# A change to a kernel

A Trainium2 kernel in raw Bass. Each change is traced through the code before it is run; then its result is given, and at the end why.

## The inputs

From the reference program:

~~~python
D_MODEL = 1024
BATCH = 1
SEQ = 1024
DEPTH = 1
CHUNK = 64
HEAD_DIM = 64
A_Q_HEADS = 8
A_KV_HEADS = 2
A_GROUP = A_Q_HEADS // A_KV_HEADS
WINDOW = 128
WIN_CHUNKS = WINDOW // CHUNK
KEY_SPAN = WIN_CHUNKS * CHUNK
B_HEADS = 4
B_V_DIM = 2 * HEAD_DIM
Q_BLOCK = 128
D_FF = 4 * D_MODEL
PLE_DIM = 256
NUM_BUCKETS = 32
MAX_DISTANCE = 128
N_BIAS_HEADS = A_Q_HEADS + B_HEADS
A_Q_W = A_Q_HEADS * HEAD_DIM
A_KV_W = A_KV_HEADS * HEAD_DIM
B_QK_W = B_HEADS * 2 * HEAD_DIM
B_V_W = B_HEADS * B_V_DIM
IN_W = A_Q_W + 2 * A_KV_W + 2 * B_QK_W + B_V_W
MIX_W = A_Q_W + B_V_W
EPS = 1e-6
kernel_name = "hybrid_swa_sink_diffattn_block"
_drawn_inputs = setup_inputs
def setup_inputs(seed: int = 0) -> dict:
    key = jax.random.key(seed)
    ks = jax.random.split(key, 20)
    f32 = jnp.float32
    nrm = lambda k, shape, s: jax.random.normal(k, shape, f32) * s
    gain = lambda k, shape: 1.0 + 0.05 * jax.random.normal(k, shape, f32)
    return {
        "x": nrm(ks[0], (BATCH, SEQ, D_MODEL), 1.0),
        "p": nrm(ks[1], (DEPTH, BATCH, SEQ, PLE_DIM), 1.0),
        "attn_norm_g": gain(ks[2], (DEPTH, D_MODEL)),
        "w_in": nrm(ks[3], (DEPTH, D_MODEL, IN_W), D_MODEL ** -0.5),
        "rel_bias": nrm(ks[4], (NUM_BUCKETS, N_BIAS_HEADS), 0.5),
        "sinks": nrm(ks[5], (DEPTH, A_Q_HEADS), 1.0),
        "lam_q1": nrm(ks[6], (DEPTH, HEAD_DIM), 0.1),
        "lam_k1": nrm(ks[7], (DEPTH, HEAD_DIM), 0.1),
        "lam_q2": nrm(ks[8], (DEPTH, HEAD_DIM), 0.1),
        "lam_k2": nrm(ks[9], (DEPTH, HEAD_DIM), 0.1),
        "subln_g": gain(ks[10], (DEPTH, B_V_DIM)),
        "w_out": nrm(ks[11], (DEPTH, MIX_W, D_MODEL), MIX_W ** -0.5),
        "mlp_norm_g": gain(ks[12], (DEPTH, D_MODEL)),
        "w_up": nrm(ks[13], (DEPTH, D_MODEL, D_FF), D_MODEL ** -0.5),
        "w_down": nrm(ks[14], (DEPTH, D_FF, D_MODEL), D_FF ** -0.5),
        "ple_norm_g": gain(ks[15], (DEPTH, D_MODEL)),
        "w_ple_gate": nrm(ks[16], (DEPTH, D_MODEL, D_MODEL), D_MODEL ** -0.5),
        "w_ple_proj": nrm(ks[17], (DEPTH, PLE_DIM, D_MODEL), PLE_DIM ** -0.5),
        "final_norm_g": gain(ks[18], (D_MODEL,)),
    }
def setup_inputs(seed=0):
    import zlib
    import numpy as np
    out = dict(_drawn_inputs(seed))
    spreads = {}
    factors = {'sinks': 8.0, 'lam_q1': 104.816, 'lam_k2': 101.248, 'ple_norm_g': 23.09, 'lam_k1': 2.943}
    for name, (base, spread) in spreads.items():
        noise = np.random.default_rng([zlib.crc32(name.encode()), seed]).standard_normal(out[name].shape)
        drawn = base * np.exp(spread * noise) if base else spread * noise
        out[name] = __import__('jax').numpy.asarray(drawn.astype(out[name].dtype))
    for name, factor in factors.items():
        out[name] = (out[name] * factor).astype(out[name].dtype)
    return out
~~~

## The kernel

This version passes the check below. Parts that the changes do not touch are left out, as marked.

~~~python
from contextlib import ExitStack
import numpy as np
import concourse.bass as bass
from concourse import mybir
ALU = mybir.AluOpType
ACT = mybir.ActivationFunctionType
F32 = mybir.dt.float32
F32R = mybir.dt.float32r
AX_X = mybir.AxisListType.X
P = 128
T = 1024
D = 1024
DT = D // P
TT = T // P
HALF = T // 2
HD = 64
A_HEADS, A_KV, B_HEADS = 8, 2, 4
FF = 4096
CHUNKS = 4
PLE = 256
EPS = 1e-6
NEG = -1e30
LAM_INIT = 0.8 - 0.6 * 1.0
NBUCKET = 32
LINE = 384
VA, KA, VB, QA, QB, KB = 0, 1, 2, 6, 10, 14
V_TILES = (VA, VB, VB + 1, VB + 2, VB + 3)
N_IN = 18
# ... lines 29 to 32 left out
N_BLOCKS = GATE0 + DT
AU = 2 * TT
ORDER = (0, 7, 1, 6, 2, 5, 3, 4)
ROUNDS = [(qb + 4) // 4 for qb in ORDER]
Y_DVE, Y_ACT = (0, 2, 3, 5, 6, 7), (1, 4)
SPLIT = 5
BEFORE = [sum(ROUNDS[:k]) for k in range(TT)]
HEAD_ROUNDS = sum(ROUNDS)
# ... lines 41 to 54 left out
def build(nc, x, p, attn_norm_g, w_in, rel_bias, sinks, lam_q1, lam_k1, lam_q2, lam_k2, subln_g, w_out,
          mlp_norm_g, w_up, w_down, ple_norm_g, w_gate, w_ple, final_norm_g, onehot, out):
    ctx = ExitStack()
    with ctx:
        base = [(nc.sbuf_base + 63) // 64 * 64]
        def area(size):
            at = base[0]
            base[0] += size
            return at
        def at(name, shape, dtype, offset):
            return nc.alloc_sbuf_tensor_at(name, shape, dtype, offset=offset)
        def sem(name):
            return ctx.enter_context(nc.semaphore(name))
        KB_ = 1024
# ... lines 69 to 92 left out
        o_b = at("o_b", [P, 2 * T], F32, a_h + 20 * KB_)
        o_n = at("o_n", [P, T], F32, a_h + 28 * KB_)
# ... lines 95 to 99 left out
        o_a = at("o_a", [P, 512], F32, a_rstd)
# ... lines 101 to 108 left out
        def small(name, n, parts=P):
            return at(name, [parts, n], F32, area((4 * n + 31) // 32 * 32))
# ... lines 111 to 118 left out
        den, den_t, rden = small("den", 8), small("den_t", 8), small("rden", 8)
# ... lines 120 to 123 left out
        rs_b = small("rs_b", 8)
        mhalf, gb = small("mhalf", 8), small("gb", 1)
        assert base[0] <= nc.sbuf_usable_end, base[0] - nc.sbuf_usable_end
        ps = ctx.enter_context(nc.psum_tensor("ps", [P, 8 * 512], F32))
        def bank(b, n=1):
            return ps[:, 512 * b:512 * (b + n)]
        def y_banks(t):
            return bank((0, 4, 2)[t % 3], 2)
        def e_at(k, t):
            return T + t * T if k % 2 else t * HALF
        def s_at(k, t):
            return (2 + 2 * t) * 512 if k % 2 else t * 512
        h_save = nc.dram_tensor("h_save", [P, DT * T], F32).ap()
        line_rows = nc.dram_tensor("line_rows", [12 * P * LINE], F32).ap()
# ... lines 138 to 140 left out
        ps_free = sem("ps_free")
# ... lines 142 to 165 left out
        a_s, a_m, a_e, a_t, a_at, a_o, a_on, a_x, a_u_ok, a_r = (
            sem("a_s"), sem("a_m"), sem("a_e"), sem("a_t"), sem("a_at"), sem("a_o"), sem("a_on"), sem("a_x"),
            sem("a_u_ok"), sem("a_r"))
# ... lines 169 to 171 left out
        b_sq, b_ss, b_mean, b_rt = sem("b_sq"), sem("b_ss"), sem("b_mean"), sem("b_rt")
        b_on, b_x, b_hi = sem("b_on"), sem("b_x"), sem("b_hi")
# ... lines 174 to 186 left out
        def kview(w):
            return w.rearrange("(k p) n -> p k n", p=P)
# ... lines 189 to 192 left out
            def raw(s):
                return w_raw[:, s * D:(s + 1) * D].rearrange("p (k m) -> p k m", m=P)
            def load(b, s, src, wait=True):
                if wait:
                    sp.wait_ge(lo_done, b - 1)
                for k in range(0, DT, 4):
                    sp.dma_start(raw(s)[:, k:k + 4, :], src[:, k:k + 4, :]).then_inc(raw_full[s], 16)
            def load_qa(b, s):
                sp.wait_ge(lo_done, b - 1)
                for g in range(2):
                    c = (4 * g + b - QA) * HD
                    sp.dma_start(raw(s)[:, :, g * HD:(g + 1) * HD], win_v[:, :, c:c + HD]).then_inc(raw_full[s], 16)
            def rows(w, n):
                return w.rearrange("(j q) -> j q", q=P) if n > 1 else w.rearrange("(j q) -> j q", j=1)
# ... lines 207 to 264 left out
            def load_pw(j, s):
                sp.dma_start(pw_raw[:, 2 * s * P:(2 * s + 2) * P].rearrange("p (k m) -> p k m", m=P),
                             wple_v[:, :, bass.ds(j * P, P)]).then_inc(pw_full[s], 16)
# ... lines 268 to 283 left out
        def _(pool):
            def split_lo(b, s):
                pool.wait_ge(hi_done, b + 1)
                nc.gpsimd.tensor_tensor(w_lo[:, s * D:(s + 1) * D], w_raw[:, s * D:(s + 1) * D],
                                        w_hi[:, s * D:(s + 1) * D].bitcast(F32), ALU.subtract).then_inc(lo_done, 1)
# ... lines 289 to 302 left out
            def root(n):
                pool.wait_ge(mean_ok, n)
                nc.gpsimd.tensor_tensor(rs8[:, :], mean[:, :], mhalf[:, :], ALU.pow).then_inc(pow_ok, 1)
            root(1)
            with pool.Fori(1, KB // 2) as i:
                for s in range(2):
                    split_lo(2 * i + s, s)
            pool.wait_ge(x_ss, TT)
            nc.gpsimd.memset(qs[:, :], 0.0).then_inc(qs_zero, 1)
            pool.wait_ge(bias_in, 12 * 16)
            ba = bias_a[:, :].rearrange("p (i k) -> p i k", k=256)
            bb = bias_b[:, :].rearrange("p (i k) -> p i k", k=256)
            nc.gpsimd.memset(bb[0:64, :, 192:256], NEG).then_inc(bias_ok, 1)
            nc.gpsimd.memset(ba[0:64, :, 0:64], NEG).then_inc(bias_ok, 1)
            nc.gpsimd.memset(ba[0:64, :, 192:256], NEG).then_inc(bias_ok, 1)
            pool.wait_ge(bias_ok, 3)
            pool.wait_ge(qs_zero, 1)
            nc.gpsimd.memset(ba[64:128, :, 0:128], NEG).then_inc(bias_ok, 1)
            pool.wait_ge(bias_ok, 4)
            pool.wait_ge(ps_free, QB)
            q3 = qkv[:, :].rearrange("p (j t) -> p j t", t=T)
            qs3 = qs[:, :].rearrange("p (j t) -> p j t", t=P)
            def stage_a(i, more=True):
                for g in range(2):
                    if more:
                        pool.wait_ge(a_s, 2 * i - 1 + g)
                        pool.wait_ge(qs_ok, 2 * i + g)
                    elif g:
                        pool.wait_ge(qs_ok, 1)
                    nc.gpsimd.tensor_copy(qs3[g * HD:(g + 1) * HD, 4 * g:4 * g + 4, :],
                                          q3[g * HD:(g + 1) * HD, QA:QA + 4, bass.ds(i * P, P)]).then_inc(qs_ok, 1)
            stage_a(0, more=False)
            pool.wait_ge(qs_ok, 2)
# ... lines 336 to 338 left out
            with pool.Fori(1, TT) as i:
                stage_a(i)
            def stage_b(hh, k, reuse=True):
                u = TT * hh + k
                if reuse:
                    pool.wait_ge(a_s, AU + 2 * (u - 4) + 2)
                for t in range(2):
                    pool.wait_ge(qs_ok, AU + 2 * u + t)
                    nc.gpsimd.tensor_copy(qs3[t * HD:(t + 1) * HD, 4 * t + k % 4, :],
                                          qkv[t * HD:(t + 1) * HD, bass.ds((QB + hh) * T + ORDER[k] * P, P)]
                                          ).then_inc(qs_ok, 1)
            def square_b(hh):
                pool.wait_ge(b_oc, TT * (hh + 1))
                nc.gpsimd.tensor_tensor(o_sq[:, :], o_b[:, bass.ds((hh % 2) * T, T)], o_b[:, bass.ds((hh % 2) * T, T)],
                                        ALU.mult).then_inc(b_sq, 1)
                pool.wait_ge(b_sq, hh + 1)
            def root_b(hh):
                pool.wait_ge(b_mean, hh + 1)
                nc.gpsimd.tensor_tensor(rs_b[:, :], ssq[:, :], mhalf[:, :], ALU.pow).then_inc(b_rt, 1)
                pool.wait_ge(b_rt, hh + 1)
            pool.wait_ge(a_s, 2 * TT)
            pool.wait_ge(ps_free, KB)
            for k in range(4):
                stage_b(0, k, reuse=False)
            for k in range(4, 8):
                stage_b(0, k)
            pool.wait_ge(qs_ok, AU + 2 * TT)
            for s in range(2):
                split_lo(OUT0 + s, s)
            with pool.Fori(0, B_HEADS - 1) as hh:
# ... lines 369 to 373 left out
                for k in range(6, 8):
                    stage_b(hh + 1, k)
            pool.wait_ge(qs_ok, AU + 2 * TT * B_HEADS)
            square_b(B_HEADS - 1)
            root_b(B_HEADS - 1)
            def square(b, j, n, clears):
                pool.wait_ge(ps_free, b + 1)
                pool.wait_ge(sq_ok, n + clears)
                hj = h[:, bass.ds(j * T, T)]
                nc.gpsimd.tensor_tensor(sqt[:, :], hj, hj, ALU.mult).then_inc(sq_t, 1)
                pool.wait_ge(sq_t, n + 1)
                nc.gpsimd.tensor_tensor(acc[:, :], acc[:, :], sqt[:, :], ALU.add).then_inc(sq_ok, 1)
            def clear_acc(stats):
                pool.wait_ge(stat, stats)
                nc.gpsimd.memset(acc[:, :], 0.0).then_inc(sq_ok, 1)
            pool.wait_ge(b_m, 2 * TT * B_HEADS)
            pool.wait_ge(a_s, AU + 2 * TT * B_HEADS)
            nc.gpsimd.memset(acc[:, :], 0.0).then_inc(sq_ok, 1)
            with pool.Fori(0, DT // 2) as i:
                for s in range(2):
                    split_lo(OUT0 + 2 * i + s + 2, s)
                    square(OUT0 + 2 * i + s, 2 * i + s, 2 * i + s, 1)
            def up(c):
                with pool.Fori(0, DT // 2) as i:
                    for s in range(2):
                        b = MLP0 + 2 * DT * c + 2 * i + s
                        split_lo(b + 2, s)
                        pool.wait_ge(ps_free, b + 1)
                        tj = temp[:, s * T:(s + 1) * T]
                        nc.gpsimd.tensor_tensor(tj, tj, tj, ALU.mult).then_inc(z_sq, 1)
            root(2)
            with pool.Fori(0, CHUNKS - 1) as c:
# ... lines 406 to 418 left out
            def split_pw_lo(j, s):
                pool.wait_ge(pw_hi, j + 1)
                w = slice(2 * s * P, (2 * s + 2) * P)
                nc.gpsimd.tensor_tensor(u_lo[:, 2 * T + 2 * s * P:2 * T + (2 * s + 2) * P], pw_raw[:, w],
                                        u_hi[:, 2 * T + 2 * s * P:2 * T + (2 * s + 2) * P].bitcast(F32),
                                        ALU.subtract).then_inc(pw_lo, 1)
# ... lines 425 to 434 left out
            for n, t in enumerate(Y_ACT):
                pool.wait_ge(y_act, n + 1)
                yt = y_out[:, t * D:(t + 1) * D]
                nc.gpsimd.tensor_tensor(yt, yt, g_fin[:, :], ALU.mult).then_inc(y_pool, 1)
        @block.scalar
        def _(act):
            def split_hi(b, s, wait=True):
                if wait:
                    act.wait_ge(blk_done, b - 1)
                act.wait_ge(raw_full[s], 16 * (b - s + 2))
                nc.scalar.copy(w_hi[:, s * D:(s + 1) * D], w_raw[:, s * D:(s + 1) * D]).then_inc(hi_done, 1)
            def take_rstd(n, bank_):
                act.wait_ge(rs_ps, n)
                nc.scalar.copy(rstd[:, :], bank(bank_, 2)).then_inc(rstd_ok, 1)
            def gain_hi(t):
                act.wait_ge(x_g, t + 1)
                s = t % 2
                nc.scalar.copy(u_hi[:, :].rearrange("p (j t) -> p j t", t=T)[:, :, t * P:(t + 1) * P],
                               temp[:, s * T:(s + 1) * T].rearrange("p (j t) -> p j t", t=P)).then_inc(x_hi, 1)
            for t in range(TT):
# ... lines 455 to 461 left out
                if 2 <= t < 4:
                    split_hi(t - 2, t - 2, wait=False)
            gain_hi(TT - 1)
            act.wait_ge(lam_p, 1)
# ... lines 466 to 471 left out
            for i, v in enumerate(V_TILES):
                act.wait_ge(v_tr, i + 1)
                nc.scalar.copy(qkv[:, v * T:(v + 1) * T], bank(4 + 2 * (i % 2), 2)).then_inc(v_cp, 1)
            split_hi(9, 1)
            with act.Fori(5, N_IN // 2) as i:
                for s in range(2):
                    split_hi(2 * i + s, s)
            def exp_a(i, g):
                act.wait_ge(a_m, 2 * i + g + 1)
                for j in range(4):
                    nc.scalar.activation(e_buf[:, g * T + j * 256:g * T + (j + 1) * 256],
                                         ps[:, g * T + j * 256:g * T + (j + 1) * 256], ACT.Exp,
                                         bias=nmax_k[:, 4 * g + j:4 * g + j + 1],
                                         accum_out=den[:, 4 * g + j:4 * g + j + 1])
                nc.scalar.activation(esink[:, 4 * g:4 * g + 4], dsink[:, 4 * g:4 * g + 4], ACT.Exp).then_inc(a_e, 1)
            def evac_a(i, g):
                act.wait_ge(a_t, 2 * i + g + 1)
                nc.scalar.copy(at_buf[:, g * T:(g + 1) * T], bank(4, 2)).then_inc(a_at, 1)
            exp_a(0, 0)
            with act.Fori(0, TT - 1) as i:
                evac_a(i, 0)
                exp_a(i, 1)
                evac_a(i, 1)
                exp_a(i + 1, 0)
            evac_a(TT - 1, 0)
            exp_a(TT - 1, 1)
            evac_a(TT - 1, 1)
            def exp_b(hh, k, t):
                n = (ORDER[k] + 1) * P
                act.wait_ge(b_m, 2 * (TT * hh + k) + t + 1)
                e, sc, s = e_at(k, t), s_at(k, t), 2 * (k % 2) + t
                nc.scalar.activation(e_buf[:, e:e + n], ps[:, sc:sc + n], ACT.Exp, bias=nmax[:, s:s + 1],
                                     accum_out=den_t[:, s:s + 1]).then_inc(a_e, 1)
            def evac_b(hh, k, r):
                n = (ORDER[k] + 1) * P
                act.wait_ge(b_t, HEAD_ROUNDS * hh + BEFORE[k] + r + 1)
                w = min(HALF, n - r * HALF)
                a = (k % 2) * HALF + r * HALF
                nc.scalar.copy(at_buf[:, a:a + w], ps[:, 6 * 512:6 * 512 + w]).then_inc(a_at, 1)
            def take_b(hh, k):
                s = 2 * (k % 4)
                act.wait_ge(b_o, TT * hh + k + 1)
                nc.scalar.activation(o_b[:, bass.ds((hh % 2) * T + ORDER[k] * P, P)], ps[:, 7 * 512:7 * 512 + P], ACT.Copy,
                                     scale=rden[:, s:s + 1]).then_inc(b_oc, 1)
            def head_hi(hh, r, bank_=7):
                act.wait_ge(b_x, 2 * hh + r + 1)
                nc.scalar.activation(u_hi[:, bass.ds((4 + hh) * T + r * HALF, HALF)], bank(bank_), ACT.Copy,
                                     scale=gb[:, 0:1]).then_inc(b_hi, 1)
            def step_b(hh, k, ahead=True, prev=None):
                h1, k1 = (hh, k + 1) if k < 7 else (hh + 1, 0)
                h2, k2 = (hh, k + 2) if k < 6 else (hh + 1, k - 6)
                evac_b(hh, k, 0)
                if prev is not None and k >= 3:
                    head_hi(prev, k - 3)
                if ahead or k < 7:
                    exp_b(h1, k1, 1)
                if ROUNDS[k] == 2:
                    evac_b(hh, k, 1)
                if ahead:
                    exp_b(h2, k2, 0)
                if k or prev is not None:
                    take_b(*((hh, k - 1) if k else (prev, TT - 1)))
# ... lines 534 to 549 left out
            def gained_hi(b, j, dst, g0, n):
                act.wait_ge(ps_free, b + 1)
                nc.scalar.activation(dst[:, bass.ds(j * T, T)], h[:, bass.ds(j * T, T)], ACT.Copy,
                                     scale=g_col[:, bass.ds(g0 + j, 1)]).then_inc(act_hi, 1)
# ... lines 554 to 557 left out
            def up_step(c, i, s):
                b = MLP0 + 2 * DT * c + 2 * i + s
                split_hi(b + 2, s)
                act.wait_ge(z_sq, DT * c + 2 * i + s + 1)
                nc.scalar.copy(u_hi[:, bass.ds((2 * i + s) * T, T)], temp[:, s * T:(s + 1) * T]).then_inc(z_hid, 1)
            def up(c, first=0):
                with act.Fori(first, DT // 2) as i:
                    for s in range(2):
                        up_step(c, i, s)
# ... lines 567 to 572 left out
            def down(c):
                with act.Fori(0, DT // 2) as i:
                    for s in range(2):
                        split_hi(MLP0 + 2 * DT * c + DT + 2 * i + s + 2, s)
# ... lines 577 to 586 left out
            def split_pw_hi(j, s, wait=True):
                if wait:
                    act.wait_ge(ple_done, j - 1)
                act.wait_ge(pw_full[s], 8 * (j - s + 2))
                nc.scalar.copy(u_hi[:, 2 * T + 2 * s * P:2 * T + (2 * s + 2) * P],
                               pw_raw[:, 2 * s * P:(2 * s + 2) * P]).then_inc(pw_hi, 1)
# ... lines 593 to 599 left out
            def sigmoid(n, s):
                act.wait_ge(gt_r, n + 1)
                tj = temp[:, s * T:(s + 1) * T]
                nc.scalar.activation(tj, tj, ACT.Sigmoid).then_inc(gt_s, 1)
# ... lines 604 to 620 left out
        def _(pe):
            def passes(wh, wl, xh, xl, k, pair, first, last):
                o = [bank(pair + i) for i in range(2)]
                x0 = [slice(k * T + i * HALF, k * T + (i + 1) * HALF) for i in range(2)]
                for n, (w, xx) in enumerate(((wh, xh), (wh, xl), (wl, xh))):
                    for i in range(2):
                        mm = nc.tensor.matmul(o[i], w, xx[:, x0[i]], start=(first and n == 0), stop=(last and n == 2))
                return mm
            def wblock(b, s, xh, xl, ready=None, base_=0, free=True, pair=None, hooks=None):
                pair = 2 * s if pair is None else pair
                pe.wait_ge(lo_done, b + 1)
                if free:
                    pe.wait_ge(ps_free, b - 1)
                for k in range(DT):
                    if hooks and k in hooks:
                        hooks[k]()
                    if ready is not None:
                        pe.wait_ge(ready, base_ + k + 1)
                    w0 = s * D + k * P
                    mm = passes(w_hi[:, w0:w0 + P], w_lo[:, w0:w0 + P], xh, xl, k, pair, k == 0, k == DT - 1)
                mm.then_inc(blk_done, 1)
            def half_block(s, half, ks):
                for k in ks:
                    w0 = s * D + k * P
                    wh, wl = w_hi[:, w0:w0 + P], w_lo[:, w0:w0 + P]
                    x0 = slice(k * T + half * HALF, k * T + (half + 1) * HALF)
                    for n, (w, xx) in enumerate(((wh, u_hi), (wh, u_lo), (wl, u_hi))):
                        mm = nc.tensor.matmul(bank(2 * s + half), w, xx[:, x0], start=(k == 0 and n == 0),
                                              stop=(k == DT - 1 and n == 2))
                return mm
            def spread(n, bank_):
                pe.wait_ge(diag_ok, n)
                for i in range(2):
                    mm = nc.tensor.matmul(bank(bank_ + i), ones[:, :], diag[:, i * HALF:(i + 1) * HALF],
                                          start=True, stop=True)
                mm.then_inc(rs_ps, 1)
# ... lines 657 to 659 left out
            def turn(t):
                pe.wait_ge(x_in[t], 16)
                if t >= 2:
                    pe.wait_ge(x_h, t - 1)
                pair = 4 + 2 * (t % 2)
                if t == 1:
                    pe.wait_ge(g_ok, 1)
                for j in range(DT):
                    mm = nc.tensor.transpose(ps[:, pair * 512 + j * P:pair * 512 + (j + 1) * P],
                                             x_raw[:, t * D + j * P:t * D + (j + 1) * P], ident[:, :])
                mm.then_inc(x_tr, 1)
# ... lines 671 to 687 left out
            def four_lines(n):
                for i in range(4 * n, 4 * n + 4):
                    pe.wait_ge(hw_ok, i + 1)
                    if n:
                        pe.wait_ge(ln_sb, i - 3)
                    o = (4 + i % 4) * 512
                    nc.tensor.matmul(ps[:, o:o + LINE], ones[0:NBUCKET, :], hotw[:, (i % 4) * LINE:(i % 4 + 1) * LINE],
                                     start=True, stop=True).then_inc(ln_ps, 1)
            def turn_v(i):
                v = V_TILES[i]
                if i == 0:
                    pe.wait_ge(ln_sb, 12)
                    pe.wait_ge(ps_free, VB + 4)
                if i >= 2:
                    pe.wait_ge(v_cp, i - 1)
                for t in range(TT):
                    o = (4 + 2 * (i % 2)) * 512 + t * P
                    mm = nc.tensor.transpose(ps[:, o:o + P], qkv[:, v * T + t * P:v * T + (t + 1) * P], ident[:, :])
                mm.then_inc(v_tr, 1)
# ... lines 707 to 712 left out
            with pe.Fori(4, N_IN // 2 - 1) as i:
                for s in range(2):
                    wblock(2 * i + s, s, u_hi, u_lo)
            def score_a(i, g, k0):
                pe.wait_ge(qs_ok, 2 * i + g + 1)
                if not isinstance(i, int) or i > 0:
                    pe.wait_ge(a_e, 2 * (i - 1) + g + 1)
                for j in range(4):
                    mm = nc.tensor.matmul(ps[:, g * T + j * 256:g * T + (j + 1) * 256],
                                          qs[:, (4 * g + j) * P:(4 * g + j + 1) * P],
                                          qkv[:, bass.ds(KA * T + k0, 256)], start=True, stop=True)
                mm.then_inc(a_s, 1)
            def trans_a(i, g):
                pe.wait_ge(a_e, 2 * i + g + 1)
                if not (isinstance(i, int) and i == 0 and g == 0):
                    pe.wait_ge(a_at, 2 * i + g)
                for j in range(4):
                    for kt in range(2):
                        o = 4 * 512 + (2 * j + kt) * P
                        e = g * T + j * 256 + kt * P
                        mm = nc.tensor.transpose(ps[:, o:o + P], e_buf[:, e:e + P], ident[:, :])
                mm.then_inc(a_t, 1)
            def pv_a(i, g, k0):
                pe.wait_ge(a_at, 2 * i + g + 1)
                if g == 0 and isinstance(i, int) and i == 0:
                    pe.wait_ge(ps_free, N_IN)
                elif g == 0:
                    pe.wait_ge(a_on, i)
                for j in range(4):
                    for kt in range(2):
                        o = 6 * 512 + (4 * g + j) * HD
                        mm = nc.tensor.matmul(ps[:, o:o + HD], at_buf[:, g * T + (2 * j + kt) * P:g * T + (2 * j + kt + 1) * P],
                                              qkv[:, bass.ds(VA * T + k0 + kt * P + g * HD, HD)],
                                              start=(kt == 0), stop=(kt == 1))
                mm.then_inc(a_o, 1)
            def out_a(i):
                pe.wait_ge(a_on, i + 1)
                for j in range(4):
                    mm = nc.tensor.transpose(ps[:, 7 * 512 + j * P:7 * 512 + (j + 1) * P],
                                             o_a[:, j * P:(j + 1) * P], ident[:, :])
                mm.then_inc(a_x, 1)
            def tile_a(i, k0, k1, prev=True, ahead=True, filler=None):
                for g in range(2):
                    if ahead:
                        score_a(i + 1, g, k1)
                    else:
                        score_b(0, 0, g)
                    trans_a(i, g)
                    if prev and g == 0:
                        out_a(i - 1)
                    pv_a(i, g, k0)
            def score_b(hh, k, t):
                u = TT * hh + k
                n = (ORDER[k] + 1) * P
                pe.wait_ge(qs_ok, AU + 2 * u + t + 1)
                if isinstance(hh, int) and hh == 0 and k < 2:
                    pe.wait_ge(a_e, 2 * TT - 1 + k)
                    if k:
                        pe.wait_ge(a_at, 2 * TT)
                else:
                    pe.wait_ge(a_e, AU + 2 * (u - 2) + t + 1)
                for c in range(0, n, HALF):
                    w = min(HALF, n - c)
                    q0, s0 = (4 * t + k % 4) * P, s_at(k, t) + c
                    mm = nc.tensor.matmul(ps[:, s0:s0 + w], qs[:, q0:q0 + P],
                                          qkv[:, bass.ds((KB + hh) * T + c, w)], start=True, stop=True)
                mm.then_inc(a_s, 1)
            def trans_b(hh, k, r):
                pe.wait_ge(b_a, TT * hh + k + 1)
                pe.wait_ge(a_at, AU + HEAD_ROUNDS * hh + BEFORE[k] + r)
                for n in range(4 * r, min(4 * r + 4, ORDER[k] + 1)):
                    o, e = 6 * 512 + (n - 4 * r) * P, e_at(k, 0) + n * P
                    mm = nc.tensor.transpose(ps[:, o:o + P], e_buf[:, e:e + P], ident[:, :])
                mm.then_inc(b_t, 1)
            def pv_b(hh, k):
                u = TT * hh + k
                pe.wait_ge(a_at, AU + HEAD_ROUNDS * hh + BEFORE[k] + ROUNDS[k])
                if not (isinstance(hh, int) and u == 0):
                    pe.wait_ge(b_oc, u)
                for n in range(ORDER[k] + 1):
                    a = (k % 2) * HALF + n * P
                    mm = nc.tensor.matmul(ps[:, 7 * 512:7 * 512 + P], at_buf[:, a:a + P],
                                          qkv[:, bass.ds((VB + hh) * T + n * P, P)], start=(n == 0),
                                          stop=(n == ORDER[k]))
                mm.then_inc(b_o, 1)
            def out_b(hh, r, bank_=7):
                pe.wait_ge(b_on, hh + 1)
                for n in range(4):
                    mm = nc.tensor.transpose(ps[:, bank_ * 512 + n * P:bank_ * 512 + (n + 1) * P],
                                             o_n[:, (4 * r + n) * P:(4 * r + n + 1) * P], ident[:, :])
                mm.then_inc(b_x, 1)
            def step_b(hh, k, ahead=True, prev=None):
                h2, k2 = (hh, k + 2) if k < 6 else (hh + 1, k - 6)
                if ahead:
                    score_b(h2, k2, 0)
                trans_b(hh, k, 0)
                if prev is not None and k >= 3:
                    pe.wait_ge(b_oc, TT * hh + k - 1)
                    out_b(prev, k - 3)
                if ahead:
                    score_b(h2, k2, 1)
                if ROUNDS[k] == 2:
                    trans_b(hh, k, 1)
                if prev is not None and k >= 3:
                    pe.wait_ge(a_u_ok, TT + 2 * prev + k - 2)
                if k or prev is not None:
                    pv_b(*((hh, k - 1) if k else (prev, TT - 1)))
            def first_scores():
                pe.wait_ge(ps_free, N_IN - 2)
                score_a(0, 0, 0)
                score_a(0, 1, 0)
            pe.wait_ge(v_cp, len(V_TILES))
            wblock(N_IN - 2, 0, u_hi, u_lo, pair=4, hooks={2: first_scores})
            wblock(N_IN - 1, 1, u_hi, u_lo, pair=6)
            pe.wait_ge(ps_free, N_IN - 1)
            tile_a(0, 0, 0, prev=False)
            with pe.Fori(1, TT - 1) as i:
                tile_a(i, (i - 1) * P, i * P)
            tile_a(TT - 1, (TT - 2) * P, None, ahead=False)
            out_a(TT - 1)
            for t in range(2):
                score_b(0, 1, t)
            pe.wait_ge(a_u_ok, TT)
            for k in range(SPLIT):
                step_b(0, k)
            with pe.Fori(0, B_HEADS - 1) as hh:
                for k in range(SPLIT, TT):
                    step_b(hh, k)
# ... lines 841 to 845 left out
            def last_head():
                pe.wait_ge(b_oc, TT * B_HEADS)
                out_b(B_HEADS - 1, 0)
                pe.wait_ge(a_at, AU + HEAD_ROUNDS * B_HEADS)
                out_b(B_HEADS - 1, 1, 6)
            pe.wait_ge(a_u_ok, TT + 2 * B_HEADS - 2)
            pe.wait_ge(a_e, AU + 2 * TT * B_HEADS)
            wblock(OUT0, 0, u_hi, u_lo,
                   hooks={5: last_head, 7: lambda: pe.wait_ge(a_u_ok, TT + 2 * B_HEADS)})
            wblock(OUT0 + 1, 1, u_hi, u_lo)
            with pe.Fori(1, DT // 2) as i:
                for s in range(2):
                    wblock(OUT0 + 2 * i + s, s, u_hi, u_lo)
            def sums(n, bank_, last=None):
                pe.wait_ge(sq_ok, (DT + 1) * n - (last is not None))
                for t in range(TT):
                    o = bank_ * 512 + t
                    mm = nc.tensor.matmul(ps[:, o:o + 1], acc[:, t * P:(t + 1) * P], ones[:, 0:1], start=True,
                                          stop=last is None)
                    if last is not None:
                        mm = nc.tensor.matmul(ps[:, o:o + 1], last[:, t * P:(t + 1) * P], ones[:, 0:1], start=False,
                                              stop=True)
                mm.then_inc(stat, 1)
            def up(c, first=0):
                with pe.Fori(first, DT // 2) as i:
                    for s in range(2):
                        wblock(MLP0 + 2 * DT * c + 2 * i + s, s, z_hi, z_lo)
            def down(c):
                with pe.Fori(0, DT // 2) as i:
                    for s in range(2):
                        wblock(MLP0 + 2 * DT * c + DT + 2 * i + s, s, u_hi, u_lo, z_ok, DT * c)
# ... lines 877 to 881 left out
            with pe.Fori(1, CHUNKS) as c:
                up(c)
                down(c)
            def ple(j, s, free=True):
                pe.wait_ge(pw_lo, j + 1)
                if free:
                    pe.wait_ge(ps_free, GATE0 + j - 1)
                for k in range(2):
                    w0 = 2 * T + (2 * s + k) * P
                    mm = passes(u_hi[:, w0:w0 + P], u_lo[:, w0:w0 + P], u_hi, u_lo, k, 4 + 2 * s, k == 0, k == 1)
                mm.then_inc(ple_done, 1)
            def turn_ple(k):
                for t in range(TT):
                    o = (4 + 2 * k) * 512 + t * P
                    mm = nc.tensor.transpose(ps[:, o:o + P], p_raw[:, t * PLE + k * P:t * PLE + (k + 1) * P],
                                             ident[:, :])
                mm.then_inc(ple_tr, 1)
            def turn_second():
                pe.wait_ge(rstd_ok, 3)
                turn_ple(1)
# ... lines 902 to 914 left out
            def turn_y(t, js):
                o = (0, 4, 2)[t % 3] * 512
                for j in js:
                    mm = nc.tensor.transpose(ps[:, o + j * P:o + (j + 1) * P],
                                             h[:, j * T + t * P:j * T + (t + 1) * P], ident[:, :])
                return mm
# ... lines 921 to 937 left out
        def _(dve):
# ... lines 939 to 966 left out
            def hot_row(i):
                o = 0 if i < A_HEADS else LINE
                nc.vector.tensor_scalar(hotw[:, (i % 4) * LINE:(i % 4 + 1) * LINE], hot[:, o:o + LINE],
                                        relb[:, i:i + 1], None, ALU.mult).then_inc(hw_ok, 1)
            for i in range(4):
                hot_row(i)
            def mean_square(n, sums_):
                nc.vector.tensor_scalar(mean[:, :], sums_, 1.0 / D, EPS, ALU.mult, ALU.add).then_inc(mean_ok, 1)
            def diagonals(n):
                dve.wait_ge(pow_ok, n)
                nc.vector.tensor_tensor(diag[:, :].rearrange("p (t q) -> p t q", q=P),
                                        ident[:, :].unsqueeze(1).to_broadcast([P, TT, P]),
                                        rs8[:, :].unsqueeze(2).to_broadcast([P, TT, P]), ALU.mult).then_inc(diag_ok, 1)
            dve.wait_ge(x_ss, TT)
            mean_square(1, ssq[:, :])
            diagonals(1)
            dve.wait_ge(rstd_ok, 1)
            def project(b, s, scale, pair=None):
                dve.wait_ge(blk_done, b + 1)
                nc.vector.scalar_tensor_tensor(out=qkv[:, bass.ds(b * T, T)], in0=bank(2 * s if pair is None else pair, 2), scalar=scale,
                                               in1=rstd[:, :], op0=ALU.mult, op1=ALU.mult).then_inc(ps_free, 1)
            project(0, 0, 1.0)
            project(1, 1, 1.0)
            for i in range(12):
                dve.wait_ge(ln_ps, i + 1)
                nc.vector.tensor_copy(lines[:, i * LINE:(i + 1) * LINE],
                                      ps[:, (4 + i % 4) * 512:(4 + i % 4) * 512 + LINE]).then_inc(ln_sb, 1)
                if i + 4 < 12:
                    hot_row(i + 4)
# ... lines 996 to 1008 left out
            dve.wait_ge(bias_ok, 4)
            def soft_a(i, g, n, first=False):
                dve.wait_ge(a_s, 2 * i + g + 1)
                sc = ps[:, g * T:(g + 1) * T].rearrange("p (j k) -> p j k", k=256)
# ... lines 1013 to 1020 left out
                dve.wait_ge(a_r, n + 1)
                nc.vector.tensor_reduce(kmax[:, c], sc, AX_X, ALU.max, negate=True).then_inc(a_r, 1)
                dve.wait_ge(a_r, n + 2)
                nc.vector.tensor_tensor(nmax_k[:, c], kmax[:, c], nsink[:, c], ALU.min).then_inc(a_r, 1)
                dve.wait_ge(a_r, n + 3)
                nc.vector.tensor_tensor(dsink[:, c], sink[:, c], nmax_k[:, c], ALU.add).then_inc(a_m, 1)
            def den_a(i, g, n):
                c = slice(4 * g, 4 * g + 4)
                dve.wait_ge(a_e, 2 * i + g + 1)
                nc.vector.tensor_tensor(den_t[:, c], den[:, c], esink[:, c], ALU.add).then_inc(a_r, 1)
                dve.wait_ge(a_r, n + 1)
                nc.vector.reciprocal(rden[:, c], den_t[:, c]).then_inc(a_r, 1)
            def norm_a(i, n):
                dve.wait_ge(a_o, 2 * i + 2)
                dve.wait_ge(a_r, n)
                nc.vector.tensor_tensor(o_a[:, :].rearrange("p (j d) -> p j d", d=HD),
                                        bank(6).rearrange("p (j d) -> p j d", d=HD),
                                        rden[:, :].unsqueeze(2).to_broadcast([P, A_HEADS, HD]), ALU.mult).then_inc(a_on, 1)
            def split_a(i):
                dve.wait_ge(a_x, i + 1)
                hi = u_hi[:, 0:4 * T].rearrange("p (j t) -> p j t", t=T)[:, :, bass.ds(i * P, P)]
                lo = u_lo[:, 0:4 * T].rearrange("p (j t) -> p j t", t=T)[:, :, bass.ds(i * P, P)]
                o = bank(7).rearrange("p (j t) -> p j t", t=P)
                nc.vector.tensor_copy(hi, o).then_inc(a_uh, 1)
                dve.wait_ge(a_uh, i + 1)
                nc.vector.tensor_tensor(lo, o, hi.bitcast(F32), ALU.subtract).then_inc(a_u_ok, 1)
            soft_a(0, 0, 0, True)
# ... lines 1048 to 1050 left out
            def tile_a(i, n, split=True, more=True):
                for g in range(2):
                    den_a(i, g, n)
                    n = n + 2
                    if more:
                        soft_a(i + 1, g, n)
                        n = n + 3
                    else:
                        soft_b(0, 0, g)
                    if split and g == 0:
                        split_a(i - 1)
                norm_a(i, n)
            def soft_b(hh, k, t):
                u = TT * hh + k
                n = (ORDER[k] + 1) * P
                w = min(n, 2 * P)
                s0 = s_at(k, t)
                dve.wait_ge(a_s, AU + 2 * u + t + 1)
                near = ps[:, s0 + n - w:s0 + n]
                nc.vector.tensor_tensor(near, near, bias_b[:, bass.ds(hh * 256 + 256 - w, w)], ALU.add).then_inc(b_r, 1)
                dve.wait_ge(b_r, 2 * u + t + 1)
                m = 2 * (k % 2) + t
                nc.vector.tensor_reduce(nmax[:, m:m + 1], ps[:, s0:s0 + n], AX_X, ALU.max, negate=True).then_inc(b_m, 1)
            def mix_b(hh, k):
                u = TT * hh + k
                n = (ORDER[k] + 1) * P
                s, r = 2 * (k % 2), 2 * (k % 4)
                dve.wait_ge(a_e, AU + 2 * u + 2)
                if not (isinstance(hh, int) and hh == 0 and k < 4):
                    dve.wait_ge(b_oc, u - 3)
                nc.vector.reciprocal(rden[:, r:r + 2], den_t[:, s:s + 2]).then_inc(b_rd, 1)
                dve.wait_ge(b_rd, u + 1)
                nc.vector.scalar_tensor_tensor(out=coef[:, :], in0=rden[:, r + 1:r + 2], scalar=den_t[:, s:s + 1],
                                               in1=nlam[:, :], op0=ALU.mult, op1=ALU.mult).then_inc(b_c, 1)
                e1 = e_buf[:, e_at(k, 0):e_at(k, 0) + n]
                e2 = e_buf[:, e_at(k, 1):e_at(k, 1) + n]
                dve.wait_ge(b_c, u + 1)
                nc.vector.scalar_tensor_tensor(out=e1, in0=e2, scalar=coef[:, 0:1], in1=e1, op0=ALU.mult,
                                               op1=ALU.add).then_inc(b_a, 1)
            def head_mean(hh):
                dve.wait_ge(b_sq, hh + 1)
                nc.vector.tensor_reduce(mean_b[:, :], o_sq[:, :].rearrange("p (q e) -> p q e", e=P), AX_X,
                                        ALU.add).then_inc(b_ss, 1)
                dve.wait_ge(b_ss, hh + 1)
                nc.vector.tensor_scalar(ssq[:, :], mean_b[:, :], 1.0 / P, EPS, ALU.mult, ALU.add).then_inc(b_mean, 1)
            def head_norm(hh):
                dve.wait_ge(b_rt, hh + 1)
                nc.vector.tensor_tensor(o_n[:, :].rearrange("p (q e) -> p q e", e=P),
                                        o_b[:, bass.ds((hh % 2) * T, T)].rearrange("p (q e) -> p q e", e=P),
                                        rs_b[:, :].unsqueeze(2).to_broadcast([P, TT, P]), ALU.mult).then_inc(b_on, 1)
            def head_lo(hh, r, bank_=7):
                dve.wait_ge(b_hi, 2 * hh + r + 1)
                cols = bass.ds((4 + hh) * T + r * HALF, HALF)
                nc.vector.scalar_tensor_tensor(out=u_lo[:, cols], in0=bank(bank_), scalar=gb[:, 0:1],
                                               in1=u_hi[:, cols].bitcast(F32), op0=ALU.mult,
                                               op1=ALU.subtract).then_inc(a_u_ok, 1)
            def step_b(hh, k, ahead=True, prev=None):
                h2, k2 = (hh, k + 2) if k < 6 else (hh + 1, k - 6)
                h1, k1 = (hh, k + 1) if k < 7 else (hh + 1, 0)
                if k < 7 or ahead:
                    soft_b(h1, k1, 1)
                if prev is not None and k >= 3:
                    head_lo(prev, k - 3)
                if ahead:
                    soft_b(h2, k2, 0)
                if k < 7 or ahead:
                    mix_b(h1, k1)
                if prev is not None and k == 1:
                    head_mean(prev)
                if prev is not None and k == 2:
                    head_norm(prev)
            tile_a(0, 6, split=False)
            with dve.Fori(1, TT - 1) as i:
                tile_a(i, 6 + 10 * i)
            tile_a(TT - 1, 6 + 10 * (TT - 1), more=False)
            split_a(TT - 1)
            soft_b(0, 1, 0)
            dve.wait_ge(vch, 4)
            mix_b(0, 0)
            for k in range(SPLIT):
                step_b(0, k)
            with dve.Fori(0, B_HEADS - 1) as hh:
                for k in range(SPLIT, TT):
                    step_b(hh, k)
                for k in range(SPLIT):
                    step_b(hh + 1, k, prev=hh)
            for k in range(SPLIT, TT):
                step_b(B_HEADS - 1, k, ahead=k < 6)
            head_mean(B_HEADS - 1)
            head_norm(B_HEADS - 1)
            for r in range(2):
                head_lo(B_HEADS - 1, r, 7 - r)
            def residual(b, j, s):
                dve.wait_ge(blk_done, b + 1)
                hj = h[:, bass.ds(j * T, T)]
                nc.vector.tensor_tensor(hj, bank(2 * s, 2), hj, ALU.add).then_inc(ps_free, 1)
            def gained_lo(j, g0, n):
                dve.wait_ge(act_hi, n + 1)
                nc.vector.scalar_tensor_tensor(out=z_lo[:, bass.ds(j * T, T)], in0=h[:, bass.ds(j * T, T)],
                                               scalar=g_col[:, bass.ds(g0 + j, 1)],
                                               in1=z_hi[:, bass.ds(j * T, T)].bitcast(F32), op0=ALU.mult,
                                               op1=ALU.subtract).then_inc(act_ok, 1)
# ... lines 1153 to 1161 left out
            def token_norm(n, bank_):
                dve.wait_ge(stat, n - 1)
                mean_square(n, ps[:, bank_ * 512:bank_ * 512 + TT])
                diagonals(n)
                dve.wait_ge(rstd_ok, n)
            token_norm(2, 5)
            def up(c):
                with dve.Fori(0, DT // 2) as i:
                    for s in range(2):
                        j = 2 * i + s
                        tj = temp[:, s * T:(s + 1) * T]
                        dve.wait_ge(blk_done, MLP0 + 2 * DT * c + j + 1)
                        nc.vector.scalar_tensor_tensor(out=tj, in0=bank(2 * s, 2), scalar=0.0, in1=rstd[:, :],
                                                       op0=ALU.max, op1=ALU.mult).then_inc(ps_free, 1)
                        dve.wait_ge(z_hid, DT * c + j + 1)
                        nc.vector.tensor_tensor(u_lo[:, bass.ds(j * T, T)], tj, u_hi[:, bass.ds(j * T, T)].bitcast(F32),
                                                ALU.subtract).then_inc(z_ok, 1)
# ... lines 1179 to 1193 left out
            with dve.Fori(0, DT // 2) as i:
                for s in range(2):
# ... lines 1196 to 1198 left out
                    dve.wait_ge(blk_done, GATE0 + j + 1)
                    nc.vector.tensor_tensor(tj, bank(2 * s, 2), rstd[:, :], ALU.mult).then_inc(gt_r, 1)
                    dve.wait_ge(gt_s, j + 1)
                    dve.wait_ge(ple_done, j + 1)
# ... lines 1203 to 1217 left out
INPUTS = ["x", "p", "attn_norm_g", "w_in", "rel_bias", "sinks", "lam_q1", "lam_k1", "lam_q2", "lam_k2", "subln_g",
          "w_out", "mlp_norm_g", "w_up", "w_down", "ple_norm_g", "w_ple_gate", "w_ple_proj", "final_norm_g"]
def kernel(**inputs):
# ... lines 1221 to 1224 left out
    def give(name, a):
        arrays[name] = a
        args.append(nc.dram_tensor(name, a.shape, mybir.dt.from_np(a.dtype), kind="ExternalInput").ap())
# ... lines 1228 to 1233 left out
    args.append(nc.dram_tensor("out_0", (1, T, D), F32, kind="ExternalOutput").ap())
# ... lines 1235 to 1238 left out
~~~

## The check

Each version is built for the chip and then run in the instruction-level simulator with its race detector on. The run must end, and the outputs must be finite and agree with the reference within bounds. A version can fail by a data race, a semaphore race, a deadlock, NaN or inf, wrong values, a read of memory that it has not written, or a refusal by the build. The simulator fills memory that was never written with NaN and refuses most reads of bytes that still belong to an earlier tile.

## Change 1, to the kernel above

~~~diff
--- before.py
+++ after.py
@@ -489,12 +489,12 @@
                 nc.scalar.copy(at_buf[:, g * T:(g + 1) * T], bank(4, 2)).then_inc(a_at, 1)
             exp_a(0, 0)
             with act.Fori(0, TT - 1) as i:
+                exp_a(i, 1)
                 evac_a(i, 0)
-                exp_a(i, 1)
+                exp_a(i + 1, 0)
                 evac_a(i, 1)
-                exp_a(i + 1, 0)
+            exp_a(TT - 1, 1)
             evac_a(TT - 1, 0)
-            exp_a(TT - 1, 1)
             evac_a(TT - 1, 1)
             def exp_b(hh, k, t):
                 n = (ORDER[k] + 1) * P
@@ -734,10 +734,10 @@
                 mm.then_inc(a_t, 1)
             def pv_a(i, g, k0):
                 pe.wait_ge(a_at, 2 * i + g + 1)
-                if g == 0 and isinstance(i, int) and i == 0:
+                if isinstance(i, int) and i == 0 and g == 0:
                     pe.wait_ge(ps_free, N_IN)
-                elif g == 0:
-                    pe.wait_ge(a_on, i)
+                else:
+                    pe.wait_ge(a_on, 2 * i + g)
                 for j in range(4):
                     for kt in range(2):
                         o = 6 * 512 + (4 * g + j) * HD
@@ -746,21 +746,24 @@
                                               start=(kt == 0), stop=(kt == 1))
                 mm.then_inc(a_o, 1)
             def out_a(i):
-                pe.wait_ge(a_on, i + 1)
+                pe.wait_ge(a_on, 2 * i + 2)
                 for j in range(4):
                     mm = nc.tensor.transpose(ps[:, 7 * 512 + j * P:7 * 512 + (j + 1) * P],
                                              o_a[:, j * P:(j + 1) * P], ident[:, :])
                 mm.then_inc(a_x, 1)
-            def tile_a(i, k0, k1, prev=True, ahead=True, filler=None):
+            def tile_a(i, km, k0, k1, prev=True, ahead=True):
                 for g in range(2):
                     if ahead:
                         score_a(i + 1, g, k1)
                     else:
                         score_b(0, 0, g)
                     trans_a(i, g)
-                    if prev and g == 0:
-                        out_a(i - 1)
-                    pv_a(i, g, k0)
+                    if g == 1:
+                        if prev:
+                            out_a(i - 1)
+                        pv_a(i, 0, k0)
+                    elif prev:
+                        pv_a(i - 1, 1, km)
             def score_b(hh, k, t):
                 u = TT * hh + k
                 n = (ORDER[k] + 1) * P
@@ -825,10 +828,12 @@
             wblock(N_IN - 2, 0, u_hi, u_lo, pair=4, hooks={2: first_scores})
             wblock(N_IN - 1, 1, u_hi, u_lo, pair=6)
             pe.wait_ge(ps_free, N_IN - 1)
-            tile_a(0, 0, 0, prev=False)
-            with pe.Fori(1, TT - 1) as i:
-                tile_a(i, (i - 1) * P, i * P)
-            tile_a(TT - 1, (TT - 2) * P, None, ahead=False)
+            tile_a(0, None, 0, 0, prev=False)
+            tile_a(1, 0, 0, P)
+            with pe.Fori(2, TT - 1) as i:
+                tile_a(i, (i - 2) * P, (i - 1) * P, i * P)
+            tile_a(TT - 1, (TT - 3) * P, (TT - 2) * P, None, ahead=False)
+            pv_a(TT - 1, 1, (TT - 2) * P)
             out_a(TT - 1)
             for t in range(2):
                 score_b(0, 1, t)
@@ -1030,12 +1035,13 @@
                 nc.vector.tensor_tensor(den_t[:, c], den[:, c], esink[:, c], ALU.add).then_inc(a_r, 1)
                 dve.wait_ge(a_r, n + 1)
                 nc.vector.reciprocal(rden[:, c], den_t[:, c]).then_inc(a_r, 1)
-            def norm_a(i, n):
-                dve.wait_ge(a_o, 2 * i + 2)
+            def norm_a(i, g, n):
+                dve.wait_ge(a_o, 2 * i + g + 1)
                 dve.wait_ge(a_r, n)
-                nc.vector.tensor_tensor(o_a[:, :].rearrange("p (j d) -> p j d", d=HD),
-                                        bank(6).rearrange("p (j d) -> p j d", d=HD),
-                                        rden[:, :].unsqueeze(2).to_broadcast([P, A_HEADS, HD]), ALU.mult).then_inc(a_on, 1)
+                nc.vector.tensor_tensor(o_a[:, g * 256:(g + 1) * 256].rearrange("p (j d) -> p j d", d=HD),
+                                        ps[:, 6 * 512 + g * 256:6 * 512 + (g + 1) * 256].rearrange("p (j d) -> p j d", d=HD),
+                                        rden[:, 4 * g:4 * g + 4].unsqueeze(2).to_broadcast([P, 4, HD]),
+                                        ALU.mult).then_inc(a_on, 1)
             def split_a(i):
                 dve.wait_ge(a_x, i + 1)
                 hi = u_hi[:, 0:4 * T].rearrange("p (j t) -> p j t", t=T)[:, :, bass.ds(i * P, P)]
@@ -1057,9 +1063,13 @@
                         n = n + 3
                     else:
                         soft_b(0, 0, g)
-                    if split and g == 0:
-                        split_a(i - 1)
-                norm_a(i, n)
+                    if g == 0 and split:
+                        norm_a(i - 1, 1, n)
+                    if g == 1:
+                        if split:
+                            split_a(i - 1)
+                        norm_a(i, 0, n)
+                return n
             def soft_b(hh, k, t):
                 u = TT * hh + k
                 n = (ORDER[k] + 1) * P
@@ -1122,7 +1132,8 @@
             tile_a(0, 6, split=False)
             with dve.Fori(1, TT - 1) as i:
                 tile_a(i, 6 + 10 * i)
-            tile_a(TT - 1, 6 + 10 * (TT - 1), more=False)
+            n = tile_a(TT - 1, 6 + 10 * (TT - 1), more=False)
+            norm_a(TT - 1, 1, n)
             split_a(TT - 1)
             soft_b(0, 1, 0)
             dve.wait_ge(vch, 4)
~~~

### Trace

1. Hunks in order.
   - ACT loop: each `exp_a` moves ahead of an `evac_a`. This touches `e_buf`, `den`, `esink`, `at_buf`, banks 0-5, `a_m`, `a_e`, `a_t`, `a_at`.
   - `pv_a`: the `a_on` wait becomes `2 * i + g`, for both g (bank 6).
   - `out_a`: the wait becomes `2 * i + 2`. PE `tile_a` gains `km` and delays `pv_a(i, 1)` into the next tile.
   - PE driver: tile 1 is peeled, the loop runs 2 to 6, and a trailing `pv_a(7, 1, 6P)` is added.
   - `norm_a` is split by g: halves of `o_a`, bank 6 and `rden`.
   - DVE `tile_a`: norm of (i-1, 1) at g=0; `split_a(i - 1)` and norm of (i, 0) at g=1; it returns n. A trailing `norm_a(7, 1, n)` is added.

2. ACT order, first hunk. It is now exp(0,0), exp(0,1), evac(0,0), exp(1,0), evac(0,1), exp(1,1), evac(1,0), and so on, ending exp(7,0), evac(6,1), exp(7,1), evac(7,0), evac(7,1). Increments of `a_e` keep the sequence 2i+g+1, as do those of `a_at`. The loop covers i=0..6, so every exp and evac occurs once.

3. Can exp overwrite `e_buf` while a transpose reads it? exp(1,0) writes columns 0..1023, read by trans(0,0). It follows evac(0,0), whose `act.wait_ge(a_t, 2 * i + g + 1)` needs a_t>=1, trans(0,0) complete. exp(1,1) follows evac(0,1), a_t>=2. In the middle, exp(4,0) follows evac(3,0), a_t>=7, which is trans(3,0). At the end exp_b follows evac(7,1), a_t>=16. Each half is free in time.

4. `den` and `esink` are now rewritten earlier in ACT's program. den_a(0,0) reads `den[0:4]` on DVE. exp(1,0) waits a_m>=3, raised by soft(1,0), which DVE issues after den_a(0,0). Its chain includes `dve.wait_ge(a_r, n + 1)` and later counts, so the add has completed. exp(1,1) needs a_m>=4, after den_a(0,1). In the other direction, soft(1,0) rewrites `nmax_k` and `dsink` after den_a(0,0) waited a_e>=1, so exp(0,0) is done. soft_a is partly left out; its printed writes suffice here.

5. `at_buf` with the delayed pv. PE order: trans(0,0), trans(0,1), pv(0,0), trans(1,0), pv(0,1), trans(1,1), out(0), pv(1,0). evac(1,0) overwrites half 0 after a_t>=3, and trans(1,0) is behind pv(0,0). evac(1,1) overwrites half 1 after a_t>=4, and trans(1,1) is behind pv(0,1). The Trainium skill's TensorE page says matmuls start and complete in program order, so a_t=4 implies pv(0,1) finished. For the last tile evac_b(0,0,0) waits b_t, raised by a transpose behind pv(7,1). No overwrite arises.

6. Banks 4 and 5: trans(1,0) waits a_at>=2 and trans(1,1) waits a_at>=3, each meaning the previous evac is complete. score_b(0,1,1) uses banks 4-5 and waits a_at>=16. trans(0,0) still comes behind `pe.wait_ge(ps_free, N_IN - 1)`.

7. Does DVE read bank 6 while PE writes its other half? The skill's PSUM page makes that a collision even at disjoint columns. pv(0,1) waits a_on>=1, norm(0,0) done. pv(1,0) waits a_on>=2, norm(0,1) done. pv(1,1) waits a_on>=3. At the end pv(6,1) waits 13, pv(7,0) 14, pv(7,1) 15. In the other direction, norm(i,g) waits a_o>=2i+g+1, and the next pv cannot start until that norm is done. Reads and writes alternate strictly. Only pv(0,0) takes the `N_IN` wait; pv(0,1) in the peeled tile has g=1 and goes to the else branch, value 1.

8. The start flag in bank 6 clears bits for the whole bank. Each j group is start at kt=0 and stop at kt=1 with no other group between, and finished data are not cleared. The values of g=0 were read before g=1 starts anyway.

9. `o_a` halves. norm(0,0) writes 0..255 in tile 0; norm(0,1) writes 256..511 in tile 1; out(0) waits a_on>=2. norm(1,0) overwrites 0..255 after split_a(0), whose `dve.wait_ge(a_x, i + 1)` needs out(0) complete. Late: split_a(6) precedes norm(7,0), norm(7,1), then out(7) at a_on>=16. This holds for every tile.

10. Bank 7: out(1) writes it after a_on>=4, norm(1,1). On DVE split_a(0) precedes norm(1,0), so its two reads of bank 7 are finished behind DVE's in-order queue; norm(1,0) also waits for a_o>=3. out(7) follows norm(7,1), behind split_a(6). pv_b and trans_b follow `pe.wait_ge(a_u_ok, TT)`.

11. `rden` and the n counts. Initial soft calls give 6. In tile 0: den(0,0) to 8, soft(1,0) to 11, den(0,1) to 13, soft(1,1) to 16, norm(0,0) waits 16. In tile 1: den(1,0) to 18, soft(2,0) to 21, norm(0,1) waits 21 and reads `rden[4:8]`. The writer was reciprocal(0,1), count 13; the overwriter den(1,1) comes after norm(0,1). Tile 7 starts at 76: den gives 78, norm(6,1) waits 78; den gives 80, norm(7,0) and norm(7,1) wait 80. soft_b adds none, and n in the `more` branch is not advanced. `return n` yields 80. mix_b(0,0) rewrites `rden[0:2]` only after both norms. For `den_t`, exp_b(0,0,0) needs b_m>=1 from soft_b(0,0,0), behind den_a(7,0), whose reciprocal read is older on DVE.

12. Is there a wait cycle? Tile 0: PE score(1,0) on a_e 1, trans(0,0), score(1,1) on a_e 2; exp(0,1) needs a_m 2 from the initial soft, not any evac. trans(0,1) needs a_at 1, and evac(0,0) comes before exp(1,0). pv(0,0) gives a_o 1; DVE has passed a_s 3 and 4 and does norm(0,0).
    Tile 1: score(2,0) needs a_e 3, exp(1,0), fed by a_m 3. trans(1,0) needs a_at 2, evac(0,1) behind exp(1,0). pv(0,1) needs a_on 1, present. DVE: a_s 5 present, norm(0,1) on a_o 2. score(2,1) on a_e 4, exp(1,1), a_m 4 already raised. trans(1,1) on a_at 3. out(0) on a_on 2, which DVE raises before den(1,1). pv(1,0), then split(0) on a_x 1, norm(1,0) on a_o 3. No cycle. A middle tile shifts every number evenly.
    Tile 7: score_b(0,0,0) on a_e 15, then trans(7,0), pv(6,1), score_b(0,0,1), trans(7,1) on a_e 16, out(6), pv(7,0). DVE wants a_s 17, a_o 14, a_e 16, a_s 18, a_x 7, a_o 15, a_o 16, a_x 8, all in that issue order. Pool's stage_b needs a_s 16 and KB projections only. It ends.

13. Lines 1048 to 1050 are left out. They hold the remaining start-up DVE work; exp(0,1) now precedes evac(0,0), but score_a(0,1) and the last two wblocks wait on no a_at, so whatever order projections and soft take, evac is not needed by them.

14. V offsets: pv(0) uses 0, pv(1) 0, pv(i) (i-1)P. km is 0 in tile 1, (i-2)P for pv(i-1,1) in the loop, 5P for pv(6,1), 6P for the trailing one. Scores: tile 1 passes P for score(2), right. At i=2, km is 0, never negative.

15. Shapes in `norm_a`: 256 columns as 4 by 64, with rden 4 broadcast to [P, 4, 64], one PSUM input and SBUF output. Legal on VectorE. Heads 4g..4g+3 land at columns 256g, as pv writes them (6*512 + (4g+j)*64). Only `pv_a` and `out_a` wait on `a_on` in the printed lines, both rescaled.

16. Weighing: no fault found. The riskiest new access is norm(i,0) reading bank 6 with pv(i,1) next on the same bank; `pe.wait_ge(a_on, 2 * i + g)` closes it, and split_a before norm(i,0) closes `o_a`. The forecast is that the check is met.

Verdict before the run: it passes the check (chance of passing: 93 in 100).

### Result

The version passed the check.

## Why change 1 passed

A near version failed with a data race:

~~~text
PsumBankConflict: PSUM bank conflict (core 0): PE WRITE(ps) and the earlier DVE READ(ps) both use PSUM bank 6, partitions 0-31, and nothing orders them: the earlier instruction is DVE instruction #91 and engine PE is only synchronized with DVE instructions through #84.
Prior Instruction I-5175 : DVE TensorTensor wait:S[a_r]>=16 out=[dt.float32@o_a_73_set:[[512, 128], [1, 256]]] in=[dt.float32@ps_set+3072:[[4096, 128], [1, 256]], dt.float32@rden_97_set:[[8, 128], [1, 4], [0, 64]]] op=AluOpType.mult  update:S[a_on]++1
[cut]
~~~

From that version to this one:

~~~diff
--- before.py
+++ after.py
@@ -357,8 +357,4 @@
                 nc.gpsimd.tensor_tensor(rs_b[:, :], ssq[:, :], mhalf[:, :], ALU.pow).then_inc(b_rt, 1)
                 pool.wait_ge(b_rt, hh + 1)
-                nc.gpsimd.tensor_tensor(o_n[:, :].rearrange("p (q e) -> p q e", e=P),
-                                        o_b[:, bass.ds((hh % 2) * T, T)].rearrange("p (q e) -> p q e", e=P),
-                                        rs_b[:, :].unsqueeze(2).to_broadcast([P, TT, P]), ALU.mult).then_inc(b_on, 1)
-                pool.wait_ge(b_on, hh + 1)
             pool.wait_ge(a_s, 2 * TT)
             pool.wait_ge(ps_free, KB)
@@ -739,8 +735,8 @@
             def pv_a(i, g, k0):
                 pe.wait_ge(a_at, 2 * i + g + 1)
-                if isinstance(i, int) and i == 0:
+                if isinstance(i, int) and i == 0 and g == 0:
                     pe.wait_ge(ps_free, N_IN)
                 else:
-                    pe.wait_ge(a_on, 2 * i + g - 1)
+                    pe.wait_ge(a_on, 2 * i + g)
                 for j in range(4):
                     for kt in range(2):
@@ -1108,4 +1104,9 @@
                 dve.wait_ge(b_ss, hh + 1)
                 nc.vector.tensor_scalar(ssq[:, :], mean_b[:, :], 1.0 / P, EPS, ALU.mult, ALU.add).then_inc(b_mean, 1)
+            def head_norm(hh):
+                dve.wait_ge(b_rt, hh + 1)
+                nc.vector.tensor_tensor(o_n[:, :].rearrange("p (q e) -> p q e", e=P),
+                                        o_b[:, bass.ds((hh % 2) * T, T)].rearrange("p (q e) -> p q e", e=P),
+                                        rs_b[:, :].unsqueeze(2).to_broadcast([P, TT, P]), ALU.mult).then_inc(b_on, 1)
             def head_lo(hh, r, bank_=7):
                 dve.wait_ge(b_hi, 2 * hh + r + 1)
@@ -1127,4 +1128,6 @@
                 if prev is not None and k == 1:
                     head_mean(prev)
+                if prev is not None and k == 2:
+                    head_norm(prev)
             tile_a(0, 6, split=False)
             with dve.Fori(1, TT - 1) as i:
@@ -1146,4 +1149,5 @@
                 step_b(B_HEADS - 1, k, ahead=k < 6)
             head_mean(B_HEADS - 1)
+            head_norm(B_HEADS - 1)
             for r in range(2):
                 head_lo(B_HEADS - 1, r, 7 - r)
~~~

The easiest place to break is bank 6. `pv_a` fills one half of its columns while `norm_a` now reads the other half separately. Disjoint columns do not help: the Trainium skill's PSUM page says that two engines on the same bank and quadrant at once collide, whatever the address.

`pe.wait_ge(a_on, 2 * i + g)` holds each `pv_a` until every earlier norm has read the bank. It gives 1 for pv(0,1), 2 for pv(1,0) and 15 for pv(7,1). In return `dve.wait_ge(a_o, 2 * i + g + 1)` holds each norm until its own product is complete.

The near version waited one norm less (`2 * i + g - 1`), and both products of tile 0 took the `ps_free` wait, beside `a_at`, in place of any `a_on` wait. The read in its message, with `S[a_r]>=16`, 256 columns of `o_a` and bank 6 as input, is norm(0,0). The PE write is not named. It is likely pv(0,1), the next bank 6 write, which there waited for no `a_on`. The message has PE synchronized only through DVE #84, while the norm is #91.

The kernel before the change was protected by one norm per tile and `pe.wait_ge(a_on, i)` at g == 0. A collision on the chip is not run.

The trace in hindsight. The forecast was right. Step 7 decided it: its `a_on` values 1, 2, 3, 13, 14 and 15 recount correctly, and so do the `a_r` counts of step 11 (16, 21, 78, 80).

Step 12 is false in one place: "Pool's stage_b needs a_s 16 and KB projections only". From k = 4 on, `AU + 2 * (u - 4) + 2` asks for a_s 18 or more. No cycle follows, since score_b(0,0,0) and score_b(0,0,1) need only the first staging.

Step 13 rested on left-out lines for the start-up order, and step 4 partly on the cut soft_a. The pass settles both for the simulator: no deadlock and no race there.

To carry over. When a per-tile PSUM read is split into halves that share one bank, check that each matmul into the bank waits for the read just before it, the other half's included, and recount the semaphore values from the first tile.
